# A change to a kernel

A Trainium2 kernel in Tile for eight cores. Each change is traced through the code before it is run; then its result is given, and at the end why.

## The inputs

From the reference program:

~~~python
D_MODEL = 2048
BATCH = 1
SEQ = 512
DEPTH = 1
CTX_LEN = 256
GRID_W = 64
D_MIX = D_MODEL
D_FOURIER = D_MIX // 4
N_FGROUPS = 4
FG_DIM = D_FOURIER // N_FGROUPS
D_SSD = D_MIX - D_FOURIER
SSD_HEAD_DIM = 64
SSD_HEADS = D_SSD // SSD_HEAD_DIM
SSD_GROUPS = 4
HEADS_PER_GROUP = SSD_HEADS // SSD_GROUPS
D_STATE = 128
D_CONV = 5
CONV_DIM = D_SSD + 2 * SSD_GROUPS * D_STATE
CHUNK = 128
D_IN_PROJ = D_FOURIER + D_SSD + CONV_DIM + 2 * SSD_HEADS
D_FF = 4 * D_MODEL
EPS = 1e-6
kernel_name = 'hybrid_fnet_ssd_dit_trunk'
_drawn_inputs = setup_float32
def setup_float32(seed: int = 0) -> dict:
    key = jax.random.key(0)
    ks = jax.random.split(key, 24)
    f32 = jnp.float32
    nrm = lambda k, shape, s: jax.random.normal(k, shape, f32) * s
    u_dt = jax.random.uniform(ks[12], (DEPTH, 2, SSD_HEADS), f32)
    dt0 = jnp.exp(u_dt * (np.log(0.1) - np.log(0.001)) + np.log(0.001)).astype(f32)
    dt_bias = dt0 + jnp.log(-jnp.expm1(-dt0))
    return {
        'x': nrm(ks[0], (BATCH, SEQ, D_MODEL), 1.0),
        'c': nrm(ks[1], (BATCH, D_MODEL), 1.0),
        'ctx': nrm(ks[2], (BATCH, CTX_LEN, D_MODEL), 1.0),
        'c_ctx': nrm(ks[3], (D_MODEL,), 1.0),
        'w_ada': nrm(ks[4], (DEPTH, D_MODEL, 6 * D_MODEL), 0.5 * D_MODEL ** -0.5),
        'b_ada': nrm(ks[5], (DEPTH, 6 * D_MODEL), 0.02),
        'g_mix': 1.0 + nrm(ks[6], (DEPTH, D_MODEL), 0.02),
        'w_in': nrm(ks[7], (DEPTH, D_MODEL, D_IN_PROJ), D_MODEL ** -0.5),
        'conv_w': nrm(ks[8], (DEPTH, D_CONV, CONV_DIM), D_CONV ** -0.5),
        'conv_b': nrm(ks[9], (DEPTH, CONV_DIM), 0.02),
        'dt_bias': dt_bias,
        'a_log': jnp.log(jax.random.uniform(ks[10], (DEPTH, 2, SSD_HEADS), f32, 1.0, 16.0)),
        'd_skip': 1.0 + nrm(ks[11], (DEPTH, SSD_HEADS), 0.1),
        'g_ssd_norm': 1.0 + nrm(ks[13], (DEPTH, D_SSD), 0.02),
        'w_fourier': nrm(ks[14], (DEPTH, N_FGROUPS, FG_DIM, FG_DIM), FG_DIM ** -0.5),
        'w_out': nrm(ks[15], (DEPTH, D_MIX, D_MODEL), D_MIX ** -0.5),
        'g_mlp': 1.0 + nrm(ks[16], (DEPTH, D_MODEL), 0.02),
        'w_mlp1': nrm(ks[17], (DEPTH, D_MODEL, D_FF), D_MODEL ** -0.5),
        'w_mlp2': nrm(ks[18], (DEPTH, D_FF, D_MODEL), D_FF ** -0.5),
        'g_final': 1.0 + nrm(ks[19], (D_MODEL,), 0.02),
    }
def setup_float32(seed=0):
    import zlib
    import numpy as np
    out = dict(_drawn_inputs(seed))
    spreads = {}
    factors = {'ctx': 5.314,
     'c_ctx': 5.732,
     'g_mix': 7.429,
     'conv_b': 7.465,
     'd_skip': 35.752,
     'g_ssd_norm': 23.375,
     'g_mlp': 6.397,
     'g_final': 8.479}
    for name, (base, spread) in spreads.items():
        noise = np.random.default_rng([zlib.crc32(name.encode()), seed]).standard_normal(out[name].shape)
        drawn = base * np.exp(spread * noise) if base else spread * noise
        out[name] = __import__('jax').numpy.asarray(drawn.astype(out[name].dtype))
    for name, factor in factors.items():
        out[name] = (out[name] * factor).astype(out[name].dtype)
    return out
def setup_inputs():
    return {k: jnp.asarray(v).astype(jnp.bfloat16) for k, v in setup_float32(0).items()}
~~~

## The kernel

This version passes the check below. Parts that the changes do not touch are left out, as marked.

~~~python
import contextlib
import numpy as np
import ml_dtypes
import concourse.bass as bass
from concourse import mybir
from concourse.libnrt import PhysicalAddress, get_dma_mask_from_physical, logical_to_physical_core_id
from concourse.kernels.custom_comms.operand import DstId, remote_transfer
BF = mybir.dt.bfloat16
F32 = mybir.dt.float32
ACTF = mybir.ActivationFunctionType
ALU = mybir.AluOpType
AX = mybir.AxisListType
EPS = 1e-6
G8 = [list(range(8))]
G2 = [[2 * i, 2 * i + 1] for i in range(4)]
NE = 8
def input_shard_spec():
    return {}
def _tables():
    i = np.arange(128)
    t, c = i[:, None], i[None, :]
    cb = np.concatenate([(t == c), (t <= c), (t >= c), (t > c), (t < c), np.ones((128, 128))], 1).astype(np.float32)
# ... lines 23 to 38 left out
    return cb.astype(b), fc.astype(b), dft.astype(b), small
def _pair_send(tc, cc, items):
    for arm in tc.SwitchCoreId([mybir.EngineType.Pool], n=128):
        base = arm.logical - arm.logical % 8
        r = (arm.logical % 8) ^ 1
        ph = logical_to_physical_core_id(base + r, arm.node_id_4, trn_type="TRN2")
        pa = PhysicalAddress.from_phys(ph)
        ok = get_dma_mask_from_physical(arm.pa.phys, ph)
        mine = [e for e in range(16) if ok >> e & 1][:NE]
        assert len(mine) == NE
        n = NE // len(items)
        cc.remote_dma_fused([remote_transfer(dst_ids=[DstId(rid=pa.rid, pnc=pa.pnc)],
                                             dma_engine_mask=sum(1 << e for e in mine[i * n:(i + 1) * n]),
                                             remote_sem=sem.sem, src=src, dst=dst) for i, (sem, src, dst) in enumerate(items)])
def kernel(tc, ins, outs):
# ... lines 54 to 56 left out
    V, S, P, T = nc.vector, nc.scalar, nc.gpsimd, nc.tensor
    sync = nc.sync
    bds = bass.ds
# ... lines 60 to 64 left out
    pid = sync.partition_id()
    grp = pid // 2
    par = pid % 2
    with contextlib.ExitStack() as es:
        cst = es.enter_context(tc.sbuf_pool(name="cst", bufs=1))
        wk = es.enter_context(tc.sbuf_pool(name="wk", bufs=1))
# ... lines 71 to 74 left out
        xp = xpool.__enter__()
        def big(n="big"):
            return ps.tile([128, 512], F32, tag="big", bufs=6, name=n)
        def trp(n="trp"):
            return ps.tile([128, 1024], BF, tag="trp", bufs=2, name=n)
        crow = cst.tile([32, 128], BF, name="crow")
        sync.dma_start(out=crow[0:16, :], in_=c_[0, :].rearrange("(k p) -> k p", p=128))
        sync.dma_start(out=crow[16:32, :], in_=cctx_[:].rearrange("(k p) -> k p", p=128))
        xt = xp.tile([96, 2048], BF, name="xt")
        sync.dma_start(out=xt[0:64, :], in_=x_[0, bds(pid * 64, 64), :])
        sync.dma_start(out=xt[64:96, :], in_=ctx_[0, bds(pid * 32, 32), :])
        cbt = cst.tile([128, 768], BF, name="cbt")
        sync.dma_start(out=cbt[:], in_=cb_d[:, :])
        ident, upp, low = cbt[:, 0:128], cbt[:, 128:256], cbt[:, 256:384]
        wmf, wmb, ones = cbt[:, 384:512], cbt[:, 512:640], cbt[:, 640:768]
        def ada_load(a, b):
            r = []
            for h in range(2):
                t = ep.tile([128, 8, 512], BF, tag="ada", bufs=3, name="ada")
                ks = slice(h * 1024, (h + 1) * 1024)
                for o, ch in ((0, a), (256, b)):
                    sync.dma_start(out=t[:, :, o:o + 256],
                                   in_=wada[0, ks, bds(pid * 256 + ch * 2048, 256)].rearrange("(k p) c -> p k c", p=128))
                r.append(t)
            return r
        ada0 = ada_load(0, 1)
        gmix = cst.tile([16, 128], BF, name="gmix")
        sync.dma_start(out=gmix[:], in_=ins["g_mix"][0, :].rearrange("(k p) -> k p", p=128))
        bad = cst.tile([2, 6, 256], BF, name="bad")
# ... lines 104 to 106 left out
        dtp = cst.tile([6, 2], BF, name="dtp")
# ... lines 108 to 110 left out
        eps = cst.tile([128, 1], F32, name="eps")
        P.memset(eps[:], EPS)
        onef = cst.tile([128, 1], F32, name="onef")
        P.memset(onef[:], 1.0)
        nh = cst.tile([128, 1], F32, name="nh")
        P.memset(nh[:], -0.5)
        wi = ep.tile([128, 16, 768], BF, name="wi")
        P.memset(wi[:, :, 646:704], 0.0)
        prm = cst.tile([7, 320], BF, name="prm")
        P.memset(prm[:], 0.0)
        identf = cst.tile([128, 128], F32, name="identf")
        V.tensor_copy(identf[:], ident)
        mf32 = cst.tile([128, 3, 128], F32, name="mf32")
        junk = xp.tile([96, 2048], BF, name="junk")
        sq2 = xp.tile([96, 2], F32, name="sq2")
        S.activation(junk[:, 0:1024], xt[:, 0:1024], ACTF.Square, accum_out=sq2[:, 0:1])
        V.scalar_tensor_tensor(junk[:, 1024:2048], xt[:, 1024:2048], 1.0, xt[:, 1024:2048], ALU.mult, ALU.mult, accum_out=sq2[:, 1:2])
        ms = xp.tile([96, 1], F32, name="ms")
        V.tensor_tensor(ms[:], sq2[:, 0:1], sq2[:, 1:2], ALU.add)
        V.tensor_scalar(ms[:], ms[:], 1.0 / 2048, EPS, ALU.mult, ALU.add)
        rs = xp.tile([96, 1], F32, name="rs")
        P.tensor_tensor(rs[:], ms[:], nh[0:96, :], ALU.pow)
        xs = xp.tile([96, 2048], BF, name="xs")
        xsh = xp.tile([128, 2, 768], BF, name="xsh")
        for h in range(2):
# ... lines 136 to 140 left out
            if h == 0:
                S.copy(xsh[:, h], pt[:, 0:768])
            else:
                V.tensor_copy(xsh[:, h], pt[:, 0:768])
        V.tensor_copy(wi[0:1, 0, 0:1], xsh[0:1, 1, 0:1])
        def wi_load(dst, off, n):
            sync.dma_start(out=wi[:, :, dst:dst + n],
                           in_=win[0, :, bds(off, n)].rearrange("(k p) c -> p k c", p=128))
        wi_load(0, 1984 + pid * 192, 256)
        wi_load(640, 4608 + pid * 3, 3)
        wi_load(643, 4632 + pid * 3, 3)
        wi_load(704, 4096 + pid * 64, 64)
        wi_load(256, 3584 + pid * 64, 64)
        T_X0, T_X1B, T_Z0, T_Z1U, T_DC = 64, 192, 384, 512, 640
        cw, cbv = ins["conv_w"], ins["conv_b"]
        for o, off, n in ((0, pid * 192, 192), (192, pid * 64 + 1536, 64), (256, pid * 64 + 2048, 64)):
            sync.dma_start(out=prm[0:5, o:o + n], in_=cw[0, :, bds(off, n)])
            sync.dma_start(out=prm[5:6, o:o + n], in_=cbv[0:1, bds(off, n)])
        sync.dma_start(out=prm[6:7, 0:192], in_=ins["g_ssd_norm"][0:1, bds(pid * 192, 192)])
        small = cst.tile([8, 708], F32, name="small")
        sync.dma_start(out=small[:], in_=small_d[:, :])
        dsk = cst.tile([3, 1], BF, name="dsk")
# ... lines 163 to 165 left out
        fct = cst.tile([128, 2, 128], BF, name="fct")
        for s in range(2):
            sync.dma_start(out=fct[:, s, :], in_=fc_d[:, bds(s * 192 + 64 - par * 64, 128)])
        dft = ep.tile([128, 2, 4, 512], BF, name="dft")
        sync.dma_start(out=dft[:].rearrange("p a b c -> p (a b c)"), in_=dft_d[:, :])
        wfo = cst.tile([128, 64], BF, name="wfo")
        sync.dma_start(out=wfo[:], in_=ins["w_fourier"][0].rearrange("g c d -> (g c) d")[
            bds(grp * 128, 128), bds(par * 64, 64)])
        xo = cst.tile([128, 4, 256], BF, name="xo")
        sync.dma_start(out=xo[:], in_=x_[0, :, bds(pid * 256, 256)].rearrange("(j p) c -> p j c", p=128))
        gml = cst.tile([2, 128], BF, name="gml")
        sync.dma_start(out=gml[:], in_=ins["g_mlp"][0, bds(pid * 256, 256)].rearrange("(k p) -> k p", p=128))
        gfb = cst.tile([128, 256], BF, name="gfb")
        sync.dma_start(out=gfb[:], in_=ins["g_final"][bds(pid * 256, 256)].partition_broadcast(128))
        pt = trp()
        T.transpose(pt[:, 0:32], crow[:], ident[0:32, 0:32])
        csil = cst.tile([128, 2, 16], BF, name="csil")
        S.activation(csil[:].rearrange("p a b -> p (a b)"), pt[:, 0:32], ACTF.Silu)
        def matvec(ada, m):
            p = big("mv")
            for k in range(16):
                T.matmul(p[0:m, :], lhsT=csil[:, 0:m, k], rhs=ada[k // 8][:, k % 8, :], start=(k == 0), stop=(k == 15))
            return p
        p = matvec(ada0, 2)
        mrow = xp.tile([2, 512], F32, name="mrow")
        V.tensor_tensor(mrow[:], p[0:2, :], bad[:, 0:2, :].rearrange("p a b -> p (a b)"), ALU.add)
        mall = xp.tile([16, 512], F32, name="mall")
        xa = ep.tile([128, 2, 8, 8, 96], BF, name="xa")
        with tc.collective(replica_groups=G8, shared_outs=[mall[:], xa[:]], sems=3) as cc:
            dst = [xa[:, h].rearrange("p r k c -> p r (k c)") for h in range(2)]
            i0 = cc.remote_dma_broadcast_einops(dst[0], xsh[:, 0], remote_sem=cc.sems[0], repeat="R p f -> S p R f")
            i1 = cc.remote_dma_broadcast_einops(dst[1], xsh[:, 1], remote_sem=cc.sems[1], repeat="R p f -> S p R f")
            i2 = cc.remote_dma_broadcast_einops(mall[:], mrow[:], remote_sem=cc.sems[2], repeat="R p f -> S (R p) f")
            cc.wait_inc(cc.sems[0], i0, acquire=[xa[:, 0]])
            cc.wait_inc(cc.sems[1], i1, acquire=[xa[:, 1]])
            cc.wait_inc(cc.sems[2], i2, acquire=[mall[:]])
        V.tensor_copy(mf32[:].rearrange("p a b -> p (a b)"), cbt[:, 384:768])
        pg = trp()
        T.transpose(pg[:, 0:16], gmix[:], ident[0:16, 0:16])
        gm = cst.tile([128, 16], F32, name="gm")
# ... lines 206 to 212 left out
        shm = cst.tile([128, 2, 16], F32, name="shm")
        scm1 = cst.tile([128, 2, 16], F32, name="scm1")
        for v in range(2):
            V.tensor_copy(shm[:, v, :].rearrange("p (r m) -> p r m", m=2), pmv[:, 0, v])
            V.scalar_tensor_tensor(scm1[:, v, :].rearrange("p (r m) -> p r m", m=2), pmv[:, 1, v], 1.0,
                                   gm[:].rearrange("p (r m) -> p r m", m=2), ALU.add, ALU.mult)
        def xk(k, lat):
            return xa[:, k // 8, :, k % 8, 0:64] if lat else xa[:, k // 8, :, k % 8, 64:96]
        for k in range(16):
# ... lines 222 to 225 left out
        mid = mpool.__enter__()
        def inproj(off, lat=True, ctx=False):
            r = []
            if lat:
                pl = big("ipl")
                for k in range(16):
                    T.matmul(pl[:].rearrange("p (r c) -> p r c", r=8), lhsT=wi[:, k, off:off + 128], rhs=xk(k, True), start=(k == 0), stop=(k == 15))
                r.append(pl)
            if ctx:
                pc = big("ipc")
                for k in range(16):
                    T.matmul(pc[:, 0:256].rearrange("p (r c) -> p r c", r=8), lhsT=wi[:, k, off:off + 128], rhs=xk(k, False), start=(k == 0), stop=(k == 15))
                r.append(pc)
            return r
        pp = trp()
        T.transpose(pp[:, 0:7], prm[:, 0:128], ident[0:7, 0:7])
        T.transpose(pp[:, 8:15], prm[:, 128:256], ident[0:7, 0:7])
        T.transpose(pp[:, 16:23], prm[:, 192:320], ident[0:7, 0:7])
        q3 = cst.tile([128, 24], F32, name="q3")
        for i in range(3):
            V.tensor_copy(q3[:, i * 8:i * 8 + 7], pp[:, i * 8:i * 8 + 7])
        qx0, qx1b, qc = q3[:, 0:8], q3[:, 8:16], q3[:, 16:24]
        dskf = cst.tile([3, 1], F32, name="dskf")
# ... lines 249 to 252 left out
        dch = cst.tile([128, 2], F32, name="dch")
        V.tensor_copy(dch[:, 0:1], pdk[:, 0:1])
        V.tensor_copy(dch[0:64, 1:2], pdk[0:64, 1:2])
        dtpf = cst.tile([6, 2], F32, name="dtpf")
        V.tensor_copy(dtpf[:], dtp[:])
        dl, dc = inproj(T_DC, True, True)
        aneg = cst.tile([6, 1], F32, name="aneg")
        S.activation(aneg[:], dtpf[:, 1:2], ACTF.Exp)
        V.tensor_scalar(aneg[:], aneg[:], -1.0, None, ALU.mult)
        dtv = mid.tile([6, 768], F32, tag="s3", bufs=3, name="dtv")
        dta = mid.tile([6, 768], F32, tag="s3", bufs=3, name="dta")
        ab = mid.tile([6, 768], F32, tag="s3", bufs=3, name="ab")
        for src, o, n in ((dl, 0, 512), (dc, 512, 256)):
            S.activation(ab[:, o:o + n], src[0:6, 0:n], ACTF.Abs, bias=dtpf[:, 0:1])
            V.tensor_scalar(dtv[:, o:o + n], src[0:6, 0:n], dtpf[:, 0:1], 0.0, ALU.add, ALU.max)
        S.activation(ab[:], ab[:], ACTF.Exp, scale=-1.0)
        S.activation(ab[:], ab[:], ACTF.Ln, bias=onef[0:6, :])
        V.tensor_tensor(dtv[:], dtv[:], ab[:], ALU.add)
        V.tensor_scalar(dta[:], dtv[:], aneg[:], None, ALU.mult)
        def padl(src, lo):
            t = mid.tile([128, 8, 68], BF, tag="padl", bufs=2, name="padl")
            P.memset(t[lo:128, :, 0:2], 0.0)
            P.memset(t[lo:128, :, 66:68], 0.0)
            V.tensor_copy(t[lo:128, :, 2:66], src[lo:128, :].rearrange("p (r c) -> p r c", r=8))
            return t
        def padc(src):
            t = mid.tile([128, 260], BF, tag="padc", bufs=2, name="padc")
            P.memset(t[:, 0:2], 0.0)
            P.memset(t[:, 258:260], 0.0)
            V.tensor_copy(t[:, 2:258], src[:, 0:256])
            return t
        def diag(q, lo):
            dg = mid.tile([128, 5, 128], BF, tag="dg", bufs=1, name="dg")
            for k in range(5):
                V.tensor_scalar(dg[lo:128, k, :], ident[lo:128, :], q[lo:128, k:k + 1], None, ALU.mult)
            return dg
        def conv_l(dg, pad, lo):
            pcv = big("pcv")
            for k in range(5):
                T.matmul(pcv[lo:128, :].rearrange("p (r c) -> p r c", r=8), lhsT=dg[lo:128, k, lo:128], rhs=pad[lo:128, :, k:k + 64], start=(k == 0), stop=(k == 4))
            return pcv
        def conv_c(dg, pad):
            pcc = big("pcc")
            for k in range(5):
                T.matmul(pcc[:, 0:256], lhsT=dg[:, k, :], rhs=pad[:, k:k + 256], start=(k == 0), stop=(k == 4))
            return pcc
        Cc = mid.tile([128, 512], BF, name="Cc")
        Bc = mid.tile([128, 768], BF, name="Bc")
# ... lines 301 to 308 left out
        dtm = mid.tile([128, 6, 18], F32, name="dtm")
        V.tensor_copy(dtm[:, :, 6:18], pdv)
        dtab = mid.tile([128, 6, 6], BF, name="dtab")
# ... lines 312 to 317 left out
        sde = mid.tile([128, 2, 6, 3], F32, name="sde")
        S.activation(sde[:], sdv, ACTF.Exp)
        SEQ = ([4, 5, 0, 1, 2, 3], [5, 4, 3, 2, 1, 0])
        pet = pq[:, 36:72].rearrange("p (j d h) -> p d j h", j=6, d=2)
        etot = mid.tile([128, 6, 2, 3], F32, name="etot")
        S.activation(etot[:, 0:2, 0], pet[:, 0, 4:6], ACTF.Exp)
        S.activation(etot[:, 2:6, 0], pet[:, 0, 0:4], ACTF.Exp)
        for i in range(1, 5):
            S.activation(etot[:, i, 1], pet[:, 1, SEQ[1][i]], ACTF.Exp)
        for d in range(2):
            V.tensor_tensor(dtm[:, :, 3 * d:3 * d + 3], dtm[:, :, 6 + 3 * d:9 + 3 * d], sde[:, d], ALU.mult)
        Ee = mid.tile([128, 4, 3, 128], BF, name="Ee")
        eC = mid.tile([128, 4, 2, 3, 128], BF, name="eC")
        for j in range(4):
            pse = big("pse")
            for h in range(3):
                for d in range(2):
                    msk, tri = ((wmf, upp), (wmb, low))[d]
                    W = mid.tile([128, 128], BF, tag="W", bufs=6, name="W")
# ... lines 337 to 345 left out
        pcv = conv_l(dgc, padC, 64)
        S.activation(Cc[64:128, :], pcv[64:128, :], ACTF.Silu, bias=qc[64:128, 5:6])
        dg1 = diag(qx1b, 0)
        x1 = mid.tile([64, 768], BF, name="x1")
        pcv = conv_l(dg1, padl(l1, 0), 0)
        S.activation(Bc[64:128, 0:512], pcv[64:128, :], ACTF.Silu, bias=qx1b[64:128, 5:6])
        S.activation(x1[:, 0:512], pcv[0:64, :], ACTF.Silu, bias=qx1b[0:64, 5:6])
        pcc = conv_c(dg1, padc(c1))
        S.activation(Bc[64:128, 512:768], pcc[64:128, 0:256], ACTF.Silu, bias=qx1b[64:128, 5:6])
        S.activation(x1[:, 512:768], pcc[0:64, 0:256], ACTF.Silu, bias=qx1b[0:64, 5:6])
        with tc.collective(replica_groups=G8, shared_outs=[Bc[0:64, :], Cc[0:64, :]], sems=1, alternate_barrier_sems=True) as cc:
            _pair_send(tc, cc, [(cc.sems[0], Cc[64:128, :], Cc[0:64, :]), (cc.sems[0], Bc[64:128, :], Bc[0:64, :])])
            cc.wait_inc(cc.sems[0], NE, acquire=[Bc[0:64, :], Cc[0:64, :]])
        (zu,) = inproj(T_Z1U)
        uT = mid.tile([128, 512], BF, name="uT")
        V.tensor_copy(uT[64:128, :], zu[64:128, :])
        with tc.collective(replica_groups=G8, shared_outs=[uT[0:64, :]], sems=1, alternate_barrier_sems=True) as cc:
            _pair_send(tc, cc, [(cc.sems[0], uT[64:128, :], uT[0:64, :])])
            cc.wait_inc(cc.sems[0], NE, acquire=[uT[0:64, :]])
        l0, c0 = inproj(T_X0, True, True)
        dg0 = diag(qx0, 0)
        x0 = mid.tile([128, 768], BF, name="x0")
        pcv = conv_l(dg0, padl(l0, 0), 0)
        S.activation(x0[:, 0:512], pcv[:], ACTF.Silu, bias=qx0[:, 5:6])
        pcc = conv_c(dg0, padc(c0))
        S.activation(x0[:, 512:768], pcc[:, 0:256], ACTF.Silu, bias=qx0[:, 5:6])
        sz1 = mid.tile([64, 512], BF, name="sz1")
        S.activation(sz1[:], zu[0:64, :], ACTF.Silu)
        sz0 = mid.tile([128, 512], BF, name="sz0")
        (pz,) = inproj(T_Z0)
        S.activation(sz0[:], pz[:], ACTF.Silu)
        pcb = big("pcb")
        for j in range(4):
            js = slice(j * 128, (j + 1) * 128)
            T.matmul(pcb[:, js], lhsT=Bc[:, js], rhs=Cc[:, js], start=True, stop=True)
        cbm = mid.tile([128, 2, 4, 128], BF, tag="s3", bufs=3, name="cbm")
        for d, tri in ((0, upp), (1, low)):
            V.tensor_tensor(cbm[:, d], pcb[:].rearrange("p (j c) -> p j c", j=4), tri.unsqueeze(1).to_broadcast([128, 4, 128]), ALU.mult)
        Ge = mid.tile([128, 4, 2, 3, 128], BF, name="Ge")
        st = mid.tile([128, 5, 2, 192], BF, name="st")
        xq = mid.tile([128, 4, 2, 192], BF, name="xq")
        for j in [4, 5, 0, 3, 1, 2]:
# ... lines 388 to 392 left out
            bt = mid.tile([128, 128], BF, tag="bt", bufs=2, name="bt")
            S.copy(bt[:], pt[:, 256:384])
            xw = mid.tile([128, 2, 192], BF, tag="xw", bufs=2, name="xw")
# ... lines 396 to 403 left out
            for d in range(2):
                i = SEQ[d].index(j)
                if i < 5:
                    S.copy(st[:, i, d], pst[:, d * 192:(d + 1) * 192])
        hb = mid.tile([128, 4, 2, 192], BF, name="hb")
        cur = st[:, 0]
        for i in range(1, 5):
            nx = mid.tile([128, 2, 192], F32, tag="hst", bufs=2, name="hst")
# ... lines 412 to 416 left out
        for j in range(4):
            V.tensor_tensor(eC[:, j].rearrange("p d h c -> p (d h) c"), eC[:, j].rearrange("p d h c -> p (d h) c"),
                            Cc[:, j * 128:(j + 1) * 128].unsqueeze(1).to_broadcast([128, 6, 128]), ALU.mult)
            for d in range(2):
                V.tensor_tensor(Ge[:, j, d], Ee[:, j], cbm[:, d, j].unsqueeze(1).to_broadcast([128, 3, 128]), ALU.mult)
        ypay = cst.tile([128, 2, 2, 256], BF, name="ypay")
        pab = big("pab")
        for s in range(2):
            T.matmul(pab[:, s * 64:(s + 1) * 64], lhsT=fct[:, s, :], rhs=wfo[:], start=True, stop=True)
        abf = mid.tile([128, 128], BF, name="abf")
        V.tensor_copy(abf[:], pab[:, 0:128])
        pua = big("pua")
        for j in range(4):
            T.matmul(pua[:, j * 128:(j + 1) * 128], lhsT=uT[:, j * 128:(j + 1) * 128], rhs=abf[:], start=True, stop=True)
        uab = mid.tile([128, 4, 128], BF, name="uab")
        S.copy(uab[:].rearrange("p j c -> p (j c)"), pua[:])
        pf = big("pf")
        for j in range(4):
            for s in range(2):
                T.matmul(pf[64:128, :], lhsT=uab[:, j, s * 64:(s + 1) * 64], rhs=dft[:, s, j, :],
                         start=(j == 0 and s == 0), stop=(j == 3 and s == 1))
        S.copy(ypay[64:128, :, 1, :], pf[64:128, :].rearrange("p (h c) -> p h c", h=2))
        ada1 = ada_load(2, 4)
        ada2 = ada_load(3, 5)
        wo = wk.tile([128, 8, 2, 256], BF, tag="w8", bufs=5, name="wo")
        wos = ins["w_out"][0]
        cds = bds(pid * 256, 256)
        yv = wos[512:2048, cds].rearrange("(r q) c -> q r c", q=192)
        sync.dma_start(out=wo[:, :, 0, :], in_=yv[0:128])
        sync.dma_start(out=wo[0:64, :, 1, :], in_=yv[128:192])
        sync.dma_start(out=wo[64:128, :, 1, :], in_=wos[0:512, cds].rearrange("(r q) c -> q r c", q=64))
        w1 = []
        for q in range(4):
            t = wk.tile([128, 16, 256], BF, tag="w8", bufs=5, name="w1")
            sync.dma_start(out=t[:], in_=ins["w_mlp1"][0, :, bds(pid * 1024 + q * 256, 256)].rearrange("(k p) c -> p k c", p=128))
            w1.append(t)
        p1 = matvec(ada1, 1)
        p2 = matvec(ada2, 1)
        rows = cst.tile([1, 4, 256], F32, name="rows")
        V.tensor_tensor(rows[:, 0:2, :], p1[0:1, :].rearrange("p (a b) -> p a b", a=2), bad[0:1, 2:5:2, :], ALU.add)
        V.tensor_tensor(rows[:, 2:4, :], p2[0:1, :].rearrange("p (a b) -> p a b", a=2), bad[0:1, 3:6:2, :], ALU.add)
        shall = cst.tile([8, 256], F32, name="shall")
        with tc.collective(replica_groups=G8, shared_outs=[shall[:]], sems=1) as cc:
            i0 = cc.remote_dma_broadcast_einops(shall[:], rows[:, 2, :], remote_sem=cc.sems[0], repeat="R p f -> S (R p) f")
            cc.wait_inc(cc.sems[0], i0, acquire=[shall[:]])
        pgm = big("pgm")
        for m in range(2):
            ms_ = slice(m * 128, (m + 1) * 128)
            T.matmul(pgm[:, m:m + 1], lhsT=rows[:, 0, ms_], rhs=identf[0:1, 0:1], start=True, stop=True)
            T.matmul(pgm[:, 2 + m:3 + m], lhsT=rows[:, 1, ms_], rhs=identf[0:1, 0:1], start=True, stop=True)
        T.matmul(pgm[:, 256:512], lhsT=mf32[0:1, 2, :], rhs=rows[:, 3, :], start=True, stop=True)
        ptg = trp()
        T.transpose(ptg[:, 0:2], gml[:], ident[0:2, 0:2])
        gate = cst.tile([128, 4], F32, name="gate")
        V.tensor_copy(gate[:, 0:2], pgm[:, 0:2])
        gmf = cst.tile([128, 2], F32, name="gmf")
        V.tensor_copy(gmf[:], ptg[:, 0:2])
        V.scalar_tensor_tensor(gate[:, 2:4], pgm[:, 2:4], 1.0, gmf[:], ALU.add, ALU.mult)
        gt2b = cst.tile([128, 256], F32, name="gt2b")
        V.tensor_copy(gt2b[:], pgm[:, 256:512])
        psh = big("psh")
        for m in range(2):
            T.matmul(psh[:, m * 8:(m + 1) * 8], lhsT=shall[:, m * 128:(m + 1) * 128], rhs=identf[0:8, 0:8], start=True, stop=True)
        sh2 = cst.tile([128, 8, 2], BF, name="sh2")
        V.tensor_copy(sh2[:].rearrange("p r m -> p m r"), psh[:, 0:16].rearrange("p (m r) -> p m r", m=2))
        xoT = cst.tile([128, 2, 512], BF, name="xoT")
        for m in range(2):
            pt = trp()
            for j in range(4):
                T.transpose(pt[:, j * 128:(j + 1) * 128], xo[:, j, m * 128:(m + 1) * 128], ident)
            S.copy(xoT[:, m, :], pt[:, 0:512])
        rowy = cst.tile([1, 2, 256], F32, name="rowy")
        for hf in range(2):
# ... lines 490 to 503 left out
            for i, (n, xc, sz, q) in enumerate(((128, x0, sz0, qx0), (64, x1, sz1, qx1b))):
                t1 = mid.tile([128, 256], BF, tag="yt", bufs=2, name="yt")
                V.scalar_tensor_tensor(t1[0:n, :], xc[0:n, hs], dch[0:n, i:i + 1], py[0:n, i * 256:(i + 1) * 256], ALU.mult, ALU.add)
                V.tensor_tensor(t1[0:n, :], t1[0:n, :], sz[0:n, hs], ALU.mult)
                usq = mid.tile([128, 256], BF, tag="usq", bufs=2, name="usq")
# ... lines 509 to 513 left out
        epool.__exit__(None, None, None)
        late = es.enter_context(tc.sbuf_pool(name="late", bufs=1))
        brow = late.tile([1, 4, 256], BF, name="brow")
        for q in range(4):
            pb = big("pb")
            for k in range(16):
                T.matmul(pb[0:1, 0:256], lhsT=sh2[:, k // 2, k % 2:k % 2 + 1], rhs=w1[q][:, k, :], start=(k == 0), stop=(k == 15))
            S.copy(brow[:, q, :], pb[0:1, 0:256])
        yall = [late.tile([128, 8, 512], BF, tag="yf", bufs=2, name=f"yall{h}") for h in range(2)]
        xall = [late.tile([128, 8, 512], BF, tag="xo", bufs=2, name=f"xall{h}") for h in range(2)]
        rally = [late.tile([8, 256], F32, name=f"rally{h}") for h in range(2)]
        rallx = [late.tile([8, 256], F32, name=f"rallx{h}") for h in range(2)]
        selb = late.tile([4, 512], BF, name="selb")
        V.tensor_copy(selb[:], small[0:4, 196:708])
        with tc.collective(replica_groups=G8, shared_outs=[t[:] for t in yall + rally], sems=4) as cc:
# ... lines 529 to 533 left out
            for h in range(2):
                cc.wait_inc(cc.sems[2 * h], inc[h][0], acquire=[rally[h][:]])
                cc.wait_inc(cc.sems[2 * h + 1], inc[h][1], acquire=[yall[h][:]])
        xl = late.tile([128, 2, 512], F32, name="xl")
        xpay = late.tile([128, 2, 2, 256], BF, name="xpay")
        rowx = late.tile([1, 2, 256], F32, name="rowx")
        for h in range(2):
            hs = slice(h * 256, (h + 1) * 256)
            yav = yall[h][:].rearrange("p r (a b) -> p r a b", a=2)
            pr = big("pr")
            T.matmul(pr[0:4, 0:256], lhsT=small[:, 192:196], rhs=rally[h][:], start=True, stop=True)
            lnr = late.tile([4, 256], F32, tag="lnr", bufs=2, name="lnr")
            S.activation(lnr[:], pr[0:4, 0:256], ACTF.Ln, bias=eps[0:4, :])
            rsg = late.tile([4, 256], BF, tag="rsg", bufs=2, name="rsg")
            S.activation(rsg[:], lnr[:], ACTF.Exp, scale=-0.5)
            rgb = late.tile([128, 4, 256], BF, tag="rgb", bufs=2, name="rgb")
# ... lines 550 to 565 left out
            for m in range(2):
                V.scalar_tensor_tensor(xl[:, m, hs], po[m][:, 0:256], gate[:, m:m + 1], xoT[:, m, hs], ALU.mult, ALU.add)
                xsq = late.tile([128, 256], BF, tag="xsq", bufs=2, name="xsq")
                S.activation(xsq[:], xl[:, m, hs], ACTF.Square)
                V.tensor_scalar(xpay[:, h, m, :], xl[:, m, hs], gate[:, 2 + m:3 + m], None, ALU.mult)
                T.matmul(psx[0:1, 0:256], lhsT=ones[:, 0:1], rhs=xsq[:], start=(m == 0), stop=(m == 1))
            V.tensor_copy(rowx[:, h, :], psx[0:1, 0:256])
        with tc.collective(replica_groups=G8, shared_outs=[t[:] for t in xall + rallx], sems=4) as cc:
            inc = []
            for h in range(2):
                a = cc.remote_dma_broadcast_einops(rallx[h][:], rowx[:, h, :], remote_sem=cc.sems[2 * h], repeat="R p f -> S (R p) f")
                b = cc.remote_dma_broadcast_einops(xall[h][:], xpay[:, h].rearrange("p a c -> p (a c)"), remote_sem=cc.sems[2 * h + 1], repeat="R p f -> S p R f")
                inc.append((a, b))
            for h in range(2):
                cc.wait_inc(cc.sems[2 * h], inc[h][0], acquire=[rallx[h][:]])
                cc.wait_inc(cc.sems[2 * h + 1], inc[h][1], acquire=[xall[h][:]])
        srow = late.tile([1, 512], BF, name="srow")
        rinv = late.tile([128, 4], F32, name="rinv")
        for h in range(2):
            pr = big("pr2")
            T.matmul(pr[0:1, 0:256], lhsT=mf32[0:8, 2, 0:1], rhs=rallx[h][:], start=True, stop=True)
            lns = late.tile([1, 256], F32, tag="lns", bufs=2, name="lns")
            S.activation(lns[:], pr[0:1, 0:256], ACTF.Ln, bias=eps[0:1, :], scale=1.0 / 2048)
            S.activation(srow[:, h * 256:(h + 1) * 256], lns[:], ACTF.Exp, scale=0.5)
            for jj in range(2):
                T.matmul(pr[:, 256 + jj:257 + jj], lhsT=rallx[h][:, jj * 128:(jj + 1) * 128], rhs=mf32[0:8, 2, 0:1], start=True, stop=True)
            V.tensor_scalar(rinv[:, 2 * h:2 * h + 2], pr[:, 256:258], 1.0 / 2048, EPS, ALU.mult, ALU.add)
        V.reciprocal(rinv[:], rinv[:])
        xav = [t[:].rearrange("p r (a b) -> p r a b", a=2) for t in xall]
        w2 = []
        h1a = [late.tile([128, 8, 1024], BF, name=f"h1a{q}") for q in range(4)]
        w2v = ins["w_mlp2"][0, :, cds].rearrange("(r q a p) c -> q a p r c", r=8, q=4, a=2)
        for q in range(4):
# ... lines 599 to 605 left out
            h1 = late.tile([128, 2, 512], BF, tag="h1", bufs=2, name="h1")
            for f in range(2):
                rl = late.tile([128, 512], F32, tag="rl", bufs=2, name="rl")
                S.activation(rl[:], pm2[f][:], ACTF.Relu)
                V.scalar_tensor_tensor(h1[:, f, :], pm2[f][:], 0.0, rl[:], ALU.max, ALU.mult)
            t = wk.tile([128, 8, 2, 256], BF, tag="w8", bufs=5, name="w2")
# ... lines 612 to 614 left out
            with tc.collective(replica_groups=G8, shared_outs=[h1a[q][:]], sems=1) as cc:
                i0 = cc.remote_dma_broadcast_einops(h1a[q][:], h1[:].rearrange("p a c -> p (a c)"), remote_sem=cc.sems[0], repeat="R p f -> S p R f")
                cc.wait_inc(cc.sems[0], i0, acquire=[h1a[q][:]])
        xlt = late.tile([128, 4, 256], F32, name="xlt")
        for j in range(4):
# ... lines 620 to 623 left out
        acc = [big("acc") for _ in range(4)]
        def mm2(q, j):
            for R in range(8):
                for a in range(2):
                    T.matmul(acc[j][:, 0:256], lhsT=h1a[q][:, R, a * 512 + j * 128:a * 512 + (j + 1) * 128],
                             rhs=w2[q][:, R, a, :], start=(q == 0 and R == 0 and a == 0), stop=(q == 3 and R == 7 and a == 1))
# ... lines 630 to 632 left out
        finp = [late.tile([128, 2, 8, 258], BF, tag="yf", bufs=2, name=f"fin{j}") for j in range(2)]
        fin = [finp[j // 2][:, j % 2] for j in range(4)]
        for j in range(4):
            mm2(3, j)
            t1 = late.tile([128, 256], F32, tag="ft", bufs=2, name="ft")
            V.scalar_tensor_tensor(t1[:], acc[j][:, 0:256], rinv[:, j:j + 1], gt2b[:], ALU.mult, ALU.mult)
            V.tensor_tensor(t1[:], t1[:], xlt[:, j, :], ALU.add)
            jk = late.tile([128, 256], F32, tag="jk", bufs=1, name="jk")
            pay = late.tile([128, 258], BF, tag="pay", bufs=2, name="pay")
            sq = late.tile([128, 1], F32, tag="sq", bufs=2, name="sq")
# ... lines 643 to 646 left out
            with tc.collective(replica_groups=G8, shared_outs=[fin[j]], sems=1) as cc:
                i0 = cc.remote_dma_broadcast_einops(fin[j], pay[:], remote_sem=cc.sems[0], repeat="R p f -> S p R f")
                cc.wait_inc(cc.sems[0], i0, acquire=[fin[j]])
            fs = late.tile([128, 1], F32, tag="fs", bufs=2, name="fs")
            V.tensor_reduce(fs[:], fin[j][:, :, 256:258], axis=AX.XY, op=ALU.add)
            S.activation(fs[:], fs[:], ACTF.Ln, bias=eps[:], scale=1.0 / 2048)
            S.activation(fs[:], fs[:], ACTF.Exp, scale=-0.5)
            ot = late.tile([128, 8, 256], BF, tag="xo", bufs=2, name="ot")
            V.tensor_scalar(ot[:], fin[j][:, :, 0:256], fs[:], None, ALU.mult)
            sync.dma_start(out=outs[0][0, j * 128:(j + 1) * 128, :], in_=ot[:].rearrange("p r c -> p (r c)"))
~~~

## The check

Each version is built for the chip and then run in the instruction-level simulator with its race detector on. The run must end, and the outputs must be finite and agree with the reference within bounds. A version can fail by a data race, a semaphore race, a deadlock, NaN or inf, wrong values, a read of memory that it has not written, or a refusal by the build. The simulator fills memory that was never written with NaN and refuses most reads of bytes that still belong to an earlier tile. Tile gives a tile its slot at its first write; tiles of one tag take their slots in the order in which the code first writes them, while other ready work may be reordered; a deadlock over slots is found when the kernel is built.

## Change 1, to the kernel above

~~~diff
--- before.py
+++ after.py
@@ -114,6 +114,8 @@
         P.memset(onef[:], 1.0)
         nh = cst.tile([128, 1], F32, name="nh")
         P.memset(nh[:], -0.5)
+        warm = cst.tile([128, 1], F32, name="warm")
+        S.activation(warm[:], onef[:], ACTF.Silu)
         wi = ep.tile([128, 16, 768], BF, name="wi")
         P.memset(wi[:, :, 646:704], 0.0)
         prm = cst.tile([7, 320], BF, name="prm")
@@ -142,14 +144,27 @@
                 S.copy(xsh[:, h], pt[:, 0:768])
             else:
                 V.tensor_copy(xsh[:, h], pt[:, 0:768])
-        V.tensor_copy(wi[0:1, 0, 0:1], xsh[0:1, 1, 0:1])
+        pt = trp()
+        T.transpose(pt[:, 0:32], crow[:], ident[0:32, 0:32])
+        csil = cst.tile([128, 2, 16], BF, name="csil")
+        S.activation(csil[:].rearrange("p a b -> p (a b)"), pt[:, 0:32], ACTF.Silu)
+        def matvec(ada, m):
+            p = big("mv")
+            for k in range(16):
+                T.matmul(p[0:m, :], lhsT=csil[:, 0:m, k], rhs=ada[k // 8][:, k % 8, :], start=(k == 0), stop=(k == 15))
+            return p
+        p = matvec(ada0, 2)
+        mrow = xp.tile([2, 512], F32, name="mrow")
+        V.tensor_tensor(mrow[:], p[0:2, :], bad[:, 0:2, :].rearrange("p a b -> p (a b)"), ALU.add)
+        for o in (0, 256, 320, 576, 640, 643, 704):
+            V.tensor_copy(wi[0:1, 0, o:o + 1], mrow[0:1, 0:1])
         def wi_load(dst, off, n):
             sync.dma_start(out=wi[:, :, dst:dst + n],
                            in_=win[0, :, bds(off, n)].rearrange("(k p) c -> p k c", p=128))
-        wi_load(0, 1984 + pid * 192, 256)
         wi_load(640, 4608 + pid * 3, 3)
         wi_load(643, 4632 + pid * 3, 3)
         wi_load(704, 4096 + pid * 64, 64)
+        wi_load(0, 1984 + pid * 192, 256)
         wi_load(256, 3584 + pid * 64, 64)
         T_X0, T_X1B, T_Z0, T_Z1U, T_DC = 64, 192, 384, 512, 640
         cw, cbv = ins["conv_w"], ins["conv_b"]
@@ -177,18 +192,7 @@
         sync.dma_start(out=gml[:], in_=ins["g_mlp"][0, bds(pid * 256, 256)].rearrange("(k p) -> k p", p=128))
         gfb = cst.tile([128, 256], BF, name="gfb")
         sync.dma_start(out=gfb[:], in_=ins["g_final"][bds(pid * 256, 256)].partition_broadcast(128))
-        pt = trp()
-        T.transpose(pt[:, 0:32], crow[:], ident[0:32, 0:32])
-        csil = cst.tile([128, 2, 16], BF, name="csil")
-        S.activation(csil[:].rearrange("p a b -> p (a b)"), pt[:, 0:32], ACTF.Silu)
-        def matvec(ada, m):
-            p = big("mv")
-            for k in range(16):
-                T.matmul(p[0:m, :], lhsT=csil[:, 0:m, k], rhs=ada[k // 8][:, k % 8, :], start=(k == 0), stop=(k == 15))
-            return p
-        p = matvec(ada0, 2)
-        mrow = xp.tile([2, 512], F32, name="mrow")
-        V.tensor_tensor(mrow[:], p[0:2, :], bad[:, 0:2, :].rearrange("p a b -> p (a b)"), ALU.add)
+        ada1 = ada_load(2, 4)
         mall = xp.tile([16, 512], F32, name="mall")
         xa = ep.tile([128, 2, 8, 8, 96], BF, name="xa")
         with tc.collective(replica_groups=G8, shared_outs=[mall[:], xa[:]], sems=3) as cc:
@@ -237,6 +241,7 @@
                     T.matmul(pc[:, 0:256].rearrange("p (r c) -> p r c", r=8), lhsT=wi[:, k, off:off + 128], rhs=xk(k, False), start=(k == 0), stop=(k == 15))
                 r.append(pc)
             return r
+        dl, dc = inproj(T_DC, True, True)
         pp = trp()
         T.transpose(pp[:, 0:7], prm[:, 0:128], ident[0:7, 0:7])
         T.transpose(pp[:, 8:15], prm[:, 128:256], ident[0:7, 0:7])
@@ -255,19 +260,13 @@
         V.tensor_copy(dch[0:64, 1:2], pdk[0:64, 1:2])
         dtpf = cst.tile([6, 2], F32, name="dtpf")
         V.tensor_copy(dtpf[:], dtp[:])
-        dl, dc = inproj(T_DC, True, True)
         aneg = cst.tile([6, 1], F32, name="aneg")
+        dtv = mid.tile([6, 768], F32, tag="s3", bufs=3, name="dtv")
+        dta = mid.tile([6, 768], F32, tag="s3", bufs=3, name="dta")
+        for src, o, n in ((dl, 0, 512), (dc, 512, 256)):
+            S.activation(dtv[:, o:o + n], src[0:6, 0:n], ACTF.Softplus, bias=dtpf[:, 0:1])
         S.activation(aneg[:], dtpf[:, 1:2], ACTF.Exp)
         V.tensor_scalar(aneg[:], aneg[:], -1.0, None, ALU.mult)
-        dtv = mid.tile([6, 768], F32, tag="s3", bufs=3, name="dtv")
-        dta = mid.tile([6, 768], F32, tag="s3", bufs=3, name="dta")
-        ab = mid.tile([6, 768], F32, tag="s3", bufs=3, name="ab")
-        for src, o, n in ((dl, 0, 512), (dc, 512, 256)):
-            S.activation(ab[:, o:o + n], src[0:6, 0:n], ACTF.Abs, bias=dtpf[:, 0:1])
-            V.tensor_scalar(dtv[:, o:o + n], src[0:6, 0:n], dtpf[:, 0:1], 0.0, ALU.add, ALU.max)
-        S.activation(ab[:], ab[:], ACTF.Exp, scale=-1.0)
-        S.activation(ab[:], ab[:], ACTF.Ln, bias=onef[0:6, :])
-        V.tensor_tensor(dtv[:], dtv[:], ab[:], ALU.add)
         V.tensor_scalar(dta[:], dtv[:], aneg[:], None, ALU.mult)
         def padl(src, lo):
             t = mid.tile([128, 8, 68], BF, tag="padl", bufs=2, name="padl")
@@ -326,6 +325,7 @@
             S.activation(etot[:, i, 1], pet[:, 1, SEQ[1][i]], ACTF.Exp)
         for d in range(2):
             V.tensor_tensor(dtm[:, :, 3 * d:3 * d + 3], dtm[:, :, 6 + 3 * d:9 + 3 * d], sde[:, d], ALU.mult)
+        l0, c0 = inproj(T_X0, True, True)
         Ee = mid.tile([128, 4, 3, 128], BF, name="Ee")
         eC = mid.tile([128, 4, 2, 3, 128], BF, name="eC")
         for j in range(4):
@@ -356,24 +356,39 @@
         with tc.collective(replica_groups=G8, shared_outs=[Bc[0:64, :], Cc[0:64, :]], sems=1, alternate_barrier_sems=True) as cc:
             _pair_send(tc, cc, [(cc.sems[0], Cc[64:128, :], Cc[0:64, :]), (cc.sems[0], Bc[64:128, :], Bc[0:64, :])])
             cc.wait_inc(cc.sems[0], NE, acquire=[Bc[0:64, :], Cc[0:64, :]])
+        dg0 = diag(qx0, 0)
+        x0 = mid.tile([128, 768], BF, name="x0")
+        pcv = conv_l(dg0, padl(l0, 0), 0)
+        S.activation(x0[:, 0:512], pcv[:], ACTF.Silu, bias=qx0[:, 5:6])
+        pcc = conv_c(dg0, padc(c0))
+        S.activation(x0[:, 512:768], pcc[:, 0:256], ACTF.Silu, bias=qx0[:, 5:6])
+        pab = big("pab")
+        for s in range(2):
+            T.matmul(pab[:, s * 64:(s + 1) * 64], lhsT=fct[:, s, :], rhs=wfo[:], start=True, stop=True)
+        abf = mid.tile([128, 128], BF, name="abf")
+        V.tensor_copy(abf[:], pab[:, 0:128])
         (zu,) = inproj(T_Z1U)
         uT = mid.tile([128, 512], BF, name="uT")
         V.tensor_copy(uT[64:128, :], zu[64:128, :])
         with tc.collective(replica_groups=G8, shared_outs=[uT[0:64, :]], sems=1, alternate_barrier_sems=True) as cc:
             _pair_send(tc, cc, [(cc.sems[0], uT[64:128, :], uT[0:64, :])])
             cc.wait_inc(cc.sems[0], NE, acquire=[uT[0:64, :]])
-        l0, c0 = inproj(T_X0, True, True)
-        dg0 = diag(qx0, 0)
-        x0 = mid.tile([128, 768], BF, name="x0")
-        pcv = conv_l(dg0, padl(l0, 0), 0)
-        S.activation(x0[:, 0:512], pcv[:], ACTF.Silu, bias=qx0[:, 5:6])
-        pcc = conv_c(dg0, padc(c0))
-        S.activation(x0[:, 512:768], pcc[:, 0:256], ACTF.Silu, bias=qx0[:, 5:6])
+        p1 = matvec(ada1, 1)
+        ada2 = ada_load(3, 5)
+        wo = wk.tile([128, 8, 2, 256], BF, tag="w8", bufs=5, name="wo")
+        wos = ins["w_out"][0]
+        cds = bds(pid * 256, 256)
+        yv = wos[512:2048, cds].rearrange("(r q) c -> q r c", q=192)
+        sync.dma_start(out=wo[:, :, 0, :], in_=yv[0:128])
+        sync.dma_start(out=wo[0:64, :, 1, :], in_=yv[128:192])
+        sync.dma_start(out=wo[64:128, :, 1, :], in_=wos[0:512, cds].rearrange("(r q) c -> q r c", q=64))
+        w1 = []
+        for q in range(4):
+            t = wk.tile([128, 16, 256], BF, tag="w8", bufs=5, name="w1")
+            sync.dma_start(out=t[:], in_=ins["w_mlp1"][0, :, bds(pid * 1024 + q * 256, 256)].rearrange("(k p) c -> p k c", p=128))
+            w1.append(t)
         sz1 = mid.tile([64, 512], BF, name="sz1")
         S.activation(sz1[:], zu[0:64, :], ACTF.Silu)
-        sz0 = mid.tile([128, 512], BF, name="sz0")
-        (pz,) = inproj(T_Z0)
-        S.activation(sz0[:], pz[:], ACTF.Silu)
         pcb = big("pcb")
         for j in range(4):
             js = slice(j * 128, (j + 1) * 128)
@@ -405,6 +420,9 @@
                 i = SEQ[d].index(j)
                 if i < 5:
                     S.copy(st[:, i, d], pst[:, d * 192:(d + 1) * 192])
+        sz0 = mid.tile([128, 512], BF, name="sz0")
+        (pz,) = inproj(T_Z0)
+        S.activation(sz0[:], pz[:], ACTF.Silu)
         hb = mid.tile([128, 4, 2, 192], BF, name="hb")
         cur = st[:, 0]
         for i in range(1, 5):
@@ -420,11 +438,6 @@
             for d in range(2):
                 V.tensor_tensor(Ge[:, j, d], Ee[:, j], cbm[:, d, j].unsqueeze(1).to_broadcast([128, 3, 128]), ALU.mult)
         ypay = cst.tile([128, 2, 2, 256], BF, name="ypay")
-        pab = big("pab")
-        for s in range(2):
-            T.matmul(pab[:, s * 64:(s + 1) * 64], lhsT=fct[:, s, :], rhs=wfo[:], start=True, stop=True)
-        abf = mid.tile([128, 128], BF, name="abf")
-        V.tensor_copy(abf[:], pab[:, 0:128])
         pua = big("pua")
         for j in range(4):
             T.matmul(pua[:, j * 128:(j + 1) * 128], lhsT=uT[:, j * 128:(j + 1) * 128], rhs=abf[:], start=True, stop=True)
@@ -436,49 +449,10 @@
                 T.matmul(pf[64:128, :], lhsT=uab[:, j, s * 64:(s + 1) * 64], rhs=dft[:, s, j, :],
                          start=(j == 0 and s == 0), stop=(j == 3 and s == 1))
         S.copy(ypay[64:128, :, 1, :], pf[64:128, :].rearrange("p (h c) -> p h c", h=2))
-        ada1 = ada_load(2, 4)
-        ada2 = ada_load(3, 5)
-        wo = wk.tile([128, 8, 2, 256], BF, tag="w8", bufs=5, name="wo")
-        wos = ins["w_out"][0]
-        cds = bds(pid * 256, 256)
-        yv = wos[512:2048, cds].rearrange("(r q) c -> q r c", q=192)
-        sync.dma_start(out=wo[:, :, 0, :], in_=yv[0:128])
-        sync.dma_start(out=wo[0:64, :, 1, :], in_=yv[128:192])
-        sync.dma_start(out=wo[64:128, :, 1, :], in_=wos[0:512, cds].rearrange("(r q) c -> q r c", q=64))
-        w1 = []
-        for q in range(4):
-            t = wk.tile([128, 16, 256], BF, tag="w8", bufs=5, name="w1")
-            sync.dma_start(out=t[:], in_=ins["w_mlp1"][0, :, bds(pid * 1024 + q * 256, 256)].rearrange("(k p) c -> p k c", p=128))
-            w1.append(t)
-        p1 = matvec(ada1, 1)
         p2 = matvec(ada2, 1)
         rows = cst.tile([1, 4, 256], F32, name="rows")
         V.tensor_tensor(rows[:, 0:2, :], p1[0:1, :].rearrange("p (a b) -> p a b", a=2), bad[0:1, 2:5:2, :], ALU.add)
         V.tensor_tensor(rows[:, 2:4, :], p2[0:1, :].rearrange("p (a b) -> p a b", a=2), bad[0:1, 3:6:2, :], ALU.add)
-        shall = cst.tile([8, 256], F32, name="shall")
-        with tc.collective(replica_groups=G8, shared_outs=[shall[:]], sems=1) as cc:
-            i0 = cc.remote_dma_broadcast_einops(shall[:], rows[:, 2, :], remote_sem=cc.sems[0], repeat="R p f -> S (R p) f")
-            cc.wait_inc(cc.sems[0], i0, acquire=[shall[:]])
-        pgm = big("pgm")
-        for m in range(2):
-            ms_ = slice(m * 128, (m + 1) * 128)
-            T.matmul(pgm[:, m:m + 1], lhsT=rows[:, 0, ms_], rhs=identf[0:1, 0:1], start=True, stop=True)
-            T.matmul(pgm[:, 2 + m:3 + m], lhsT=rows[:, 1, ms_], rhs=identf[0:1, 0:1], start=True, stop=True)
-        T.matmul(pgm[:, 256:512], lhsT=mf32[0:1, 2, :], rhs=rows[:, 3, :], start=True, stop=True)
-        ptg = trp()
-        T.transpose(ptg[:, 0:2], gml[:], ident[0:2, 0:2])
-        gate = cst.tile([128, 4], F32, name="gate")
-        V.tensor_copy(gate[:, 0:2], pgm[:, 0:2])
-        gmf = cst.tile([128, 2], F32, name="gmf")
-        V.tensor_copy(gmf[:], ptg[:, 0:2])
-        V.scalar_tensor_tensor(gate[:, 2:4], pgm[:, 2:4], 1.0, gmf[:], ALU.add, ALU.mult)
-        gt2b = cst.tile([128, 256], F32, name="gt2b")
-        V.tensor_copy(gt2b[:], pgm[:, 256:512])
-        psh = big("psh")
-        for m in range(2):
-            T.matmul(psh[:, m * 8:(m + 1) * 8], lhsT=shall[:, m * 128:(m + 1) * 128], rhs=identf[0:8, 0:8], start=True, stop=True)
-        sh2 = cst.tile([128, 8, 2], BF, name="sh2")
-        V.tensor_copy(sh2[:].rearrange("p r m -> p m r"), psh[:, 0:16].rearrange("p (m r) -> p m r", m=2))
         xoT = cst.tile([128, 2, 512], BF, name="xoT")
         for m in range(2):
             pt = trp()
@@ -513,12 +487,21 @@
         mpool.__exit__(None, None, None)
         epool.__exit__(None, None, None)
         late = es.enter_context(tc.sbuf_pool(name="late", bufs=1))
-        brow = late.tile([1, 4, 256], BF, name="brow")
-        for q in range(4):
-            pb = big("pb")
-            for k in range(16):
-                T.matmul(pb[0:1, 0:256], lhsT=sh2[:, k // 2, k % 2:k % 2 + 1], rhs=w1[q][:, k, :], start=(k == 0), stop=(k == 15))
-            S.copy(brow[:, q, :], pb[0:1, 0:256])
+        pgm = big("pgm")
+        for m in range(2):
+            ms_ = slice(m * 128, (m + 1) * 128)
+            T.matmul(pgm[:, m:m + 1], lhsT=rows[:, 0, ms_], rhs=identf[0:1, 0:1], start=True, stop=True)
+            T.matmul(pgm[:, 2 + m:3 + m], lhsT=rows[:, 1, ms_], rhs=identf[0:1, 0:1], start=True, stop=True)
+        T.matmul(pgm[:, 256:512], lhsT=mf32[0:1, 2, :], rhs=rows[:, 3, :], start=True, stop=True)
+        ptg = trp()
+        T.transpose(ptg[:, 0:2], gml[:], ident[0:2, 0:2])
+        gate = cst.tile([128, 4], F32, name="gate")
+        V.tensor_copy(gate[:, 0:2], pgm[:, 0:2])
+        gmf = cst.tile([128, 2], F32, name="gmf")
+        V.tensor_copy(gmf[:], ptg[:, 0:2])
+        V.scalar_tensor_tensor(gate[:, 2:4], pgm[:, 2:4], 1.0, gmf[:], ALU.add, ALU.mult)
+        gt2b = cst.tile([128, 256], F32, name="gt2b")
+        V.tensor_copy(gt2b[:], pgm[:, 256:512])
         yall = [late.tile([128, 8, 512], BF, tag="yf", bufs=2, name=f"yall{h}") for h in range(2)]
         xall = [late.tile([128, 8, 512], BF, tag="xo", bufs=2, name=f"xall{h}") for h in range(2)]
         rally = [late.tile([8, 256], F32, name=f"rally{h}") for h in range(2)]
@@ -543,9 +526,9 @@
             pr = big("pr")
             T.matmul(pr[0:4, 0:256], lhsT=small[:, 192:196], rhs=rally[h][:], start=True, stop=True)
             lnr = late.tile([4, 256], F32, tag="lnr", bufs=2, name="lnr")
-            S.activation(lnr[:], pr[0:4, 0:256], ACTF.Ln, bias=eps[0:4, :])
+            S.activation(lnr[:], pr[0:4, 0:256], ACTF.Sqrt, bias=eps[0:4, :])
             rsg = late.tile([4, 256], BF, tag="rsg", bufs=2, name="rsg")
-            S.activation(rsg[:], lnr[:], ACTF.Exp, scale=-0.5)
+            V.reciprocal(rsg[:], lnr[:])
             rgb = late.tile([128, 4, 256], BF, tag="rgb", bufs=2, name="rgb")
             for g2 in range(2):
                 prb = big("prb")
@@ -570,23 +553,35 @@
                 V.tensor_scalar(xpay[:, h, m, :], xl[:, m, hs], gate[:, 2 + m:3 + m], None, ALU.mult)
                 T.matmul(psx[0:1, 0:256], lhsT=ones[:, 0:1], rhs=xsq[:], start=(m == 0), stop=(m == 1))
             V.tensor_copy(rowx[:, h, :], psx[0:1, 0:256])
-        with tc.collective(replica_groups=G8, shared_outs=[t[:] for t in xall + rallx], sems=4) as cc:
+        shall = late.tile([8, 256], F32, name="shall")
+        with tc.collective(replica_groups=G8, shared_outs=[t[:] for t in xall + rallx] + [shall[:]], sems=5) as cc:
+            i0 = cc.remote_dma_broadcast_einops(shall[:], rows[:, 2, :], remote_sem=cc.sems[4], repeat="R p f -> S (R p) f")
             inc = []
             for h in range(2):
                 a = cc.remote_dma_broadcast_einops(rallx[h][:], rowx[:, h, :], remote_sem=cc.sems[2 * h], repeat="R p f -> S (R p) f")
                 b = cc.remote_dma_broadcast_einops(xall[h][:], xpay[:, h].rearrange("p a c -> p (a c)"), remote_sem=cc.sems[2 * h + 1], repeat="R p f -> S p R f")
                 inc.append((a, b))
+            cc.wait_inc(cc.sems[4], i0, acquire=[shall[:]])
             for h in range(2):
                 cc.wait_inc(cc.sems[2 * h], inc[h][0], acquire=[rallx[h][:]])
                 cc.wait_inc(cc.sems[2 * h + 1], inc[h][1], acquire=[xall[h][:]])
+        psh = big("psh")
+        for m in range(2):
+            T.matmul(psh[:, m * 8:(m + 1) * 8], lhsT=shall[:, m * 128:(m + 1) * 128], rhs=identf[0:8, 0:8], start=True, stop=True)
+        sh2 = cst.tile([128, 8, 2], BF, name="sh2")
+        V.tensor_copy(sh2[:].rearrange("p r m -> p m r"), psh[:, 0:16].rearrange("p (m r) -> p m r", m=2))
+        brow = late.tile([1, 4, 256], BF, name="brow")
+        for q in range(4):
+            pb = big("pb")
+            for k in range(16):
+                T.matmul(pb[0:1, 0:256], lhsT=sh2[:, k // 2, k % 2:k % 2 + 1], rhs=w1[q][:, k, :], start=(k == 0), stop=(k == 15))
+            S.copy(brow[:, q, :], pb[0:1, 0:256])
         srow = late.tile([1, 512], BF, name="srow")
         rinv = late.tile([128, 4], F32, name="rinv")
         for h in range(2):
             pr = big("pr2")
             T.matmul(pr[0:1, 0:256], lhsT=mf32[0:8, 2, 0:1], rhs=rallx[h][:], start=True, stop=True)
-            lns = late.tile([1, 256], F32, tag="lns", bufs=2, name="lns")
-            S.activation(lns[:], pr[0:1, 0:256], ACTF.Ln, bias=eps[0:1, :], scale=1.0 / 2048)
-            S.activation(srow[:, h * 256:(h + 1) * 256], lns[:], ACTF.Exp, scale=0.5)
+            S.activation(srow[:, h * 256:(h + 1) * 256], pr[0:1, 0:256], ACTF.Sqrt, bias=eps[0:1, :], scale=1.0 / 2048)
             for jj in range(2):
                 T.matmul(pr[:, 256 + jj:257 + jj], lhsT=rallx[h][:, jj * 128:(jj + 1) * 128], rhs=mf32[0:8, 2, 0:1], start=True, stop=True)
             V.tensor_scalar(rinv[:, 2 * h:2 * h + 2], pr[:, 256:258], 1.0 / 2048, EPS, ALU.mult, ALU.add)
@@ -649,8 +644,8 @@
                 cc.wait_inc(cc.sems[0], i0, acquire=[fin[j]])
             fs = late.tile([128, 1], F32, tag="fs", bufs=2, name="fs")
             V.tensor_reduce(fs[:], fin[j][:, :, 256:258], axis=AX.XY, op=ALU.add)
-            S.activation(fs[:], fs[:], ACTF.Ln, bias=eps[:], scale=1.0 / 2048)
-            S.activation(fs[:], fs[:], ACTF.Exp, scale=-0.5)
+            S.activation(fs[:], fs[:], ACTF.Sqrt, bias=eps[:], scale=1.0 / 2048)
+            V.reciprocal(fs[:], fs[:])
             ot = late.tile([128, 8, 256], BF, tag="xo", bufs=2, name="ot")
             V.tensor_scalar(ot[:], fin[j][:, :, 0:256], fs[:], None, ALU.mult)
             sync.dma_start(out=outs[0][0, j * 128:(j + 1) * 128, :], in_=ot[:].rearrange("p r c -> p (r c)"))
~~~

### Trace

1. Diff in order.
- `warm`: new `cst` tile [128,1] F32, ScalarE Silu of `onef`.
- `csil`, `matvec`, `p`, `mrow` move ahead of the `wi` loads; seven one-element copies of `mrow` into `wi` replace one copy of `xsh`; the 0:256 load moves down.
- `ada1 = ada_load(2, 4)` moves before the first collective (tag `ada`, 3 slots).
- `dl, dc` move up; Softplus replaces Abs/max/Exp/Ln; `ab` (tag `s3`) goes.
- `l0, c0` move before the `pse` loop (PSUM tag `big`, 6 slots).
- The x0 convolution and `pab`/`abf` move between the pair sends; `p1`, `ada2`, `wo`, `w1` follow the second send.
- `sz0`/`pz` move after the state loop.
- The `shall` collective is removed and folded into the x collective (5 semaphores); `pgm`, `gate`, `gt2b` move behind the opening of `late`; `psh`, `sh2`, `brow` move after that collective.
- Three Ln/Exp pairs become Sqrt, with reciprocal in two; `lns` goes.

2. `warm`: `onef` is memset on the preceding lines and Tile tracks the dependency. Nothing reads `warm`. It adds 4 useful bytes per partition. Closed.

3. Early `matvec(ada0, 2)`: `crow`, `ident`, `ada0`, `bad` are all issued on sync earlier than the first `wi_load`. Can the sync queue block on itself? `wi_load` waits for the copies, which wait for `mrow`, which waits for the `bad` load and for `p`, which waits for the `ada0` and `crow` loads. All of those stand before it; no cycle. The load of `bad` is in left-out lines 104 to 106, next to its tile and before this point. The third `trp` tile needs one of two slots, freed by the `xsh` copies.

4. Do the copies into `wi` damage weights? They write row 0, k 0, columns 0, 256, 320, 576, 640, 643, 704. Printed loads cover 0:256, 256:320, 640:643, 643:646, 704:768, each traced after the copies, so a write-after-write edge orders them and the weight lands last. Columns 320 and 576 have no printed load. The passing kernel reads T_Z0 = 384..511 and T_Z1U = 512..639, so 384:640 must be loaded; the only omission between the loads and their use that holds sync loads is lines 163 to 165, after the copies. Even if column 320 stayed unloaded, no `inproj` offset reads 320..383 (T_X1B ends at 319). Column 576 is inside T_Z1U; its load can stand only in those later lines, since every earlier line from `def wi_load` on is printed and the helper is defined after the copies. The 646:704 memset is disjoint. `mrow` to bf16 is an ordinary cast.

5. Tag `ada`, three slots. `ada0` takes 0, 1; `ada1` takes 2, then 0 once `matvec(ada0, 2)` has read its first half, which is already traced. `ada2` takes 1, and then 2 after `p1 = matvec(ada1, 1)`, traced before `ada_load(3, 5)`. `p2` reads `ada2` later. No load waits for a reader that waits behind it on sync. `ep` stays open until after `p2`.

6. Softplus: `dtv = softplus(src + dtpf)`; before, max(v,0) + ln(1 + exp(-|v|)), the same function. The bias is [6,1] F32, input PSUM, output SBUF: legal for ScalarE. Is the function name legal? The Trainium skill page on ScalarE lists some functions with an ellipsis; it does not name Softplus either way. It remains a residual doubt. Could an exponent overflow? Normalised rows carry `g_mix` near 7.4 and `w_in` has unit gain, so the latent pre-activations have spread near 8, and the context ones, scaled further through `c_ctx`, near 17, still below 88. `aneg` follows unchanged.

7. Tag `s3`: now `dtv`, `dta`, `cbm` in three slots, previously four tiles; less pressure. `cbm` is 2048 bytes in a 3072-byte slot.

8. Tag `big` with early `l0, c0`. Does the `pse` loop starve? `l1, c1, l0, c0` may occupy four of six slots. Lines 337 to 345 are left out, so further tiles per trip are not visible. However the readers of `l1` and `c1` are VectorE copies in `padl`/`padc`, independent of `pse`. `padl` has two slots: `padC` takes one, `padl(l1, 0)` the other, so `l1` can be freed; `padc` has two, so `c1` and then `c0` can be freed. `l0` alone needs `padC` released, which takes the first `conv_l`, after the `pse` trips. So at worst `l0` stays and five slots remain for `pse`, with its ScalarE readers. Even counted in strict order two slots rotate through the `pse` trips. Question closes on the printed lines.

9. Later `big` order: `pcv`(C), `pcv`, `pcc`, `pcv`(x0), `pcc`, `pab`, `zu`, `p1`, `pcb`. `dg` has one slot: dgc, dg1, dg0 are used in that order, each convolution before the next diagonal. `p1` is read by the first `rows` add, which needs only `p1` and `bad`, so the slot is not tied to later products; strictly held, it costs one of six through the state loop. `zu` frees at `sz1`, and `pcb` at `cbm`; each `pst` leaves through copies. `pz` then takes a slot and leaves through Silu. No cycle.

10. Pair sends: the order of the two collectives is unchanged; `uT[64:128]` is written before its send, and `uT[0:64]` is acquired before `pua`. `Cc`, `Bc` first halves are acquired as before. `x0` in between touches neither.

11. Tag `w8`, five slots: `wo` and four `w1` fill them; `w2` comes only in the last q loop, after `brow` and `pm2` read `w1`. `wo` was read in the output projection. `cds`, used by `w2v`, is still defined.

12. Merged collective: `shall` is in `shared_outs`, has its own `cc.sems[4]`, and its own `wait_inc` with `i0`. `rallx` and `xall` keep indices 0 to 3. Its source `rows[:, 2, :]` is complete and lives in `cst`. Can a peer write `shall` into bytes of a closed pool still in use? `shall` is listed in `shared_outs` like `yall`, also in `late`, so the same entry synchronisation covers it. Readers `psh`, `sh2`, `brow` follow the acquire. `h1` comes after `brow`.

13. Names read before the merged collective: `gate` is used in the `xl` loop; `pgm` and `gate` are written at the head of `late`. `gt2b` is used at the end. `psh` writes 16 columns of one bank with disjoint one-shot groups and no accumulation, which the PSUM rule on `first_mm` permits.

14. Sqrt: exp(-0.5 ln(v+eps)) equals 1/sqrt(v+eps); `rsg` by VectorE reciprocal into bf16 is elementwise, no accumulation. `srow` is sqrt directly, formerly exp(0.5 ln). `fs` in place is elementwise. The Trainium skill page on ScalarE measures sqrt at most 58 ULP off in [1,2), far below bf16 rounding, and advises VectorE's reciprocal with Sqrt for this purpose. Arguments are positive sums plus EPS.

15. Space: `shall` moves 1 KiB from `cst` to `late`, while `lns` frees two 1 KiB slots there. `mid` and `xp` gain no tile. No sum is needed.

16. Weighing: no fault followed from the lines. Riskiest accesses are the `mrow` gate writes into `wi`, closed by the later `wi_load` over the same bytes, and the early `l0, c0` slots, closed by the independent `padl`/`padc` readers. The remaining doubt is Softplus support and the hidden loop lines. The forecast is a pass.

Verdict before the run: it passes the check (chance of passing: 77 in 100).

### Result

The version was refused by the build.

~~~text
ValueError: Not accumulating in float32! This might be a precision bug. Fix or silence `with nc.allow_low_precision(reason=...):`
~~~

## Trying a fix

The message is a precision refusal at build time: an instruction that the build holds to a float32 result was given a narrower one. It names no line or tile. The change adds two reciprocals: `V.reciprocal(rsg[:], lnr[:])` and `V.reciprocal(fs[:], fs[:])`. `lnr` and `fs` are F32, but `rsg` is BF, so only the first writes a narrow result. The unchanged `V.reciprocal(rinv[:], rinv[:])` is F32 and built before. The old `rsg` line was a ScalarE `Exp` into BF, which was accepted; swapping it for the reciprocal set off the refusal. Step 14 took the BF output for harmless because nothing is summed. The repair can finish the reciprocal in F32 and round to BF in a separate copy. `lnr` is F32 with no other printed reader, so it can hold the result; widening `rsg` instead would change the dtype that the left-out `rgb` lines likely read.

~~~diff
--- before.py
+++ after.py
@@ -529,5 +529,6 @@
             S.activation(lnr[:], pr[0:4, 0:256], ACTF.Sqrt, bias=eps[0:4, :])
             rsg = late.tile([4, 256], BF, tag="rsg", bufs=2, name="rsg")
-            V.reciprocal(rsg[:], lnr[:])
+            V.reciprocal(lnr[:], lnr[:])
+            V.tensor_copy(rsg[:], lnr[:])
             rgb = late.tile([128, 4, 256], BF, tag="rgb", bufs=2, name="rgb")
             for g2 in range(2):
~~~

Every printed reciprocal now writes F32, and the rounding to BF is a plain copy, as elsewhere in the kernel. No tile is added; both instructions run in order on VectorE under tracked dependencies, and `lnr` keeps its two slots. The values stay within one BF rounding of the earlier form. What remains is whatever the build refusal hid: Softplus in the simulator, the early `l0, c0` slots beside the left-out loop lines, and the space of the pools. A pass is likely but not sure. Chance of passing: 72 in 100.

The patched version passed the check.

The pass confirms that the BF output of this one reciprocal brought the refusal, since nothing else changed; the patched version was not run on a chip. The patch satisfies the builder's check and keeps the Sqrt form, at the price of one more VectorE instruction per half. It only quiets that check: VectorE computes in FP32 in both forms and the result is still rounded to BF, so `rsg` is not meant to become more precise. No other printed reciprocal needs mending. That the left-out `rgb` lines read `rsg` is a guess, marked "likely".

## Why change 1 failed

The rule comes from the message: the builder does not let a result that it counts as accumulated be written in a type other than float32, unless the code stands inside `nc.allow_low_precision(reason=...)`. VectorE's reciprocal falls under that check, although each output element depends on one input element. Before the change, a ScalarE activation wrote the BF tile, and the only printed reciprocal wrote F32.

On a chip. The build refuses this version, so no program exists and nothing reaches a chip.

The trace in hindsight. Step 14 went wrong: "`rsg` by VectorE reciprocal into bf16 is elementwise, no accumulation." It had the engine, the function and the output type in hand, and assumed that the builder's low-precision check follows the mathematics of the operation. The printed code offered only a contrast: no reciprocal in the passing kernel's printed lines writes BF. The check named a refusal by the build among the failures, though not this rule.

Step 6 left `ACTF.Softplus` as a residual doubt, which step 16 carried into the forecast; the patched version still has it and passes the check, so it was no fault.

To carry over. When a change adds `V.reciprocal`, or another operation whose result the builder counts as accumulated, check the dtype of the tile that takes this result: the build refuses a type other than float32 unless it is explicitly allowed, and it does so for a reciprocal even though that sums nothing. Writing F32 and rounding in a separate copy satisfies it.
